# A change to a kernel

A Trainium2 kernel in raw Bass. Each change is traced through the code before it is run; then its result is given, and at the end why.

## The inputs

From the reference program:

~~~python
D_MODEL = 1024
BATCH = 1
SEQ = 256
DEPTH = 2
N_MIXERS = 2
EPS = 1e-6
GLA_HEADS = 4
GLA_DK = D_MODEL // 2 // GLA_HEADS
GLA_DV = D_MODEL // GLA_HEADS
GLA_GATE_RANK = 16
GLA_GATE_NORM = 16.0
GLA_CHUNK = 64
GLA_IN = 2 * GLA_HEADS * GLA_DK + 2 * GLA_HEADS * GLA_DV + GLA_GATE_RANK
MOBA_HEADS = 8
MOBA_HD = D_MODEL // MOBA_HEADS
MOBA_BLOCK = 256
MOBA_TOPK = 3
MOBA_QCHUNK = 64
MOBA_IN = 3 * MOBA_HEADS * MOBA_HD
ROPE_THETA = 10000.0
D_FF = 4 * D_MODEL
N_GLA_LAYERS = (DEPTH + 1) // 2
N_MOBA_LAYERS = DEPTH // 2
kernel_name = "hybrid_gla_moba_adaln_trunk"
_drawn_inputs = setup_inputs
def setup_inputs(seed: int = 0) -> dict:
    key = jax.random.key(seed)
    ks = jax.random.split(key, 20)
    D = D_MODEL
    nrm = lambda k, shape, fan_in: jax.random.normal(k, shape, jnp.float32) * (fan_in ** -0.5)
    x = jax.random.normal(ks[0], (BATCH, SEQ, D), jnp.float32)
    c = jax.random.normal(ks[1], (BATCH, D), jnp.float32)
    positions = jnp.broadcast_to(jnp.arange(SEQ, dtype=jnp.int32), (BATCH, SEQ))
    return {
        "x": x,
        "c": c,
        "positions": positions,
        "ada_w": nrm(ks[2], (DEPTH, D, 6 * D), D),
        "ada_b": 0.01 * jax.random.normal(ks[3], (DEPTH, 6 * D), jnp.float32),
        "norm_mix_g": 1.0 + 0.05 * jax.random.normal(ks[4], (DEPTH, D), jnp.float32),
        "norm_mlp_g": 1.0 + 0.05 * jax.random.normal(ks[5], (DEPTH, D), jnp.float32),
        "gla_w_in": nrm(ks[6], (N_GLA_LAYERS, D, GLA_IN), D),
        "gla_w_gate_up": nrm(ks[7], (N_GLA_LAYERS, GLA_GATE_RANK, GLA_HEADS * GLA_DK), GLA_GATE_RANK),
        "gla_b_gate": 0.01 * jax.random.normal(ks[8], (N_GLA_LAYERS, GLA_HEADS * GLA_DK), jnp.float32),
        "gla_onorm_g": 1.0 + 0.05 * jax.random.normal(ks[9], (N_GLA_LAYERS, GLA_DV), jnp.float32),
        "gla_w_out": nrm(ks[10], (N_GLA_LAYERS, GLA_HEADS * GLA_DV, D), GLA_HEADS * GLA_DV),
        "moba_w_in": nrm(ks[11], (N_MOBA_LAYERS, D, MOBA_IN), D),
        "moba_q_norm_g": 1.0 + 0.05 * jax.random.normal(ks[12], (N_MOBA_LAYERS, MOBA_HD), jnp.float32),
        "moba_k_norm_g": 1.0 + 0.05 * jax.random.normal(ks[13], (N_MOBA_LAYERS, MOBA_HD), jnp.float32),
        "moba_w_out": nrm(ks[14], (N_MOBA_LAYERS, MOBA_HEADS * MOBA_HD, D), MOBA_HEADS * MOBA_HD),
        "mlp_w1": nrm(ks[15], (DEPTH, D, D_FF), D),
        "mlp_w2": nrm(ks[16], (DEPTH, D_FF, D), D_FF),
    }
def setup_inputs(seed=0):
    import zlib
    import numpy as np
    out = dict(_drawn_inputs(seed))
    spreads = {}
    factors = {'gla_b_gate': 8.0, 'moba_q_norm_g': 8.0, 'moba_k_norm_g': 8.0}
    for name, (base, spread) in spreads.items():
        noise = np.random.default_rng([zlib.crc32(name.encode()), seed]).standard_normal(out[name].shape)
        drawn = base * np.exp(spread * noise) if base else spread * noise
        out[name] = __import__('jax').numpy.asarray(drawn.astype(out[name].dtype))
    for name, factor in factors.items():
        out[name] = (out[name] * factor).astype(out[name].dtype)
    return out
~~~

## The kernel

This version passes the check below. Parts that the changes do not touch are left out, as marked.

~~~python
from contextlib import ExitStack
import concourse.bass as bass
from concourse import mybir
F32 = mybir.dt.float32
F32R = mybir.dt.float32r
I32 = mybir.dt.int32
ALU = mybir.AluOpType
ACT = mybir.ActivationFunctionType
X_AXIS = mybir.AxisListType.X
P = 128
TB = 2
COLS = 512
# ... lines 13 to 21 left out
def trunk_kernel(nc, x_d, c_d, pos_d, ada_w, ada_b, mix_g, mlp_g, gla_in, gla_up, gla_bg, gla_og,
                 gla_out, moba_in, moba_qg, moba_kg, moba_out, w1_d, w2_d, eye_d, keep_d, amask_d,
                 restart_d, invf_d, out_d):
    DEPTH, D = mix_g.shape
    KC = D // P
    SEQ = x_d.shape[1]
    RANK, HDK = gla_up.shape[1:]
    DV = gla_og.shape[1]
    GH = gla_out.shape[1] // DV
    DK = HDK // GH
# ... lines 32 to 36 left out
    assert (SEQ, D, DK, HD, DV) == (TB * P, 1024, P, P, 256) and D == 2 * COLS and 2 * GH == MH
# ... lines 38 to 46 left out
    with ctx:
        def sb(name, shape, dt=F32):
            return ctx.enter_context(nc.sbuf_tensor(name, shape, dt))
        def sem(name):
            return ctx.enter_context(nc.semaphore(name))
        w_raw = sb("w_raw", [P, RAW, 2, UNIT])
        w_hi = sb("w_hi", [P, SPLIT, UNIT], F32R)
        w_lo = sb("w_lo", [P, SPLIT, UNIT], F32R)
        ada_raw = sb("ada_raw", [P, 2, KC // 2, COLS])
        ada_acc = sb("ada_acc", [P, ADA_ACC, COLS])
        x = sb("x", [P, TB, D])
        a_hi = sb("a_hi", [P, KC, SEQ], F32R)
        a_lo = sb("a_lo", [P, KC, SEQ], F32R)
        m_hi = sb("m_hi", [P, HC, SEQ], F32R)
        m_lo = sb("m_lo", [P, HC, SEQ], F32R)
        gates = sb("gates", [P, 2, D])
        eye = sb("eye", [P, P])
        keep = sb("keep", [P, P], I32)
        ones = sb("ones", [P, P])
        rows = sb("rows", [P, P])
        cols = sb("cols", [P, P])
        sel = sb("sel", [P, 1])
        c_act = sb("c_act", [P, KC])
        modc = sb("modc", [P, DEPTH, 4, KC])
        stat = sb("stat", [P, 192])
# ... lines 72 to 80 stand in the diff
        ARENA = 14 * K1 + 512
        arena = sb("arena", [P, ARENA])
        def area(at, *shape):
# ... lines 84 to 86 left out
            assert at + n <= ARENA
            v = arena[:, at:at + n]
# ... lines 89 to 94 left out
        hT = area(2 * K1, KC, SEQ)
# ... lines 96 to 102 left out
        g_z = area(6 * K1, GH, SEQ)
        k_tailT = area(6 * K1, GH, SEQ)
        g_t = area(7 * K1, GH, SEQ)
        g_e = area(8 * K1, GH, SEQ)
        att = area(8 * K1, TB, GH, P)
        g_i = area(9 * K1, GH, SEQ)
        k_inv = area(10 * K1, GH, SEQ)
        q_dec = area(11 * K1, GH, SEQ)
        k_tail = area(12 * K1, TB, GH, DK)
        g_s = area(3 * K1, GH, SEQ)
        state = [None, area(7 * K1, GH, DV), area(9 * K1, GH, DV), area(6 * K1, GH, DV)]
        restart = area(12 * K1, GH * NCH, L)
# ... lines 115 to 126 left out
        c_rows = area(2 * K1, P)[0:KC]
        ada_pre = [area((4 + 2 * i) * K1, KC // 2, COLS) for i in range(4)]
        ada_row = [area(13 * K1, 2, COLS)[0:97], area(10 * K1, 2, COLS)[0:97]]
        ps = ctx.enter_context(nc.psum_tensor("ps", [P, 8, COLS], F32))
# ... lines 131 to 136 left out
        vec_in, glr_in, out_sem = sem("vec_in"), sem("glr_in"), sem("out_sem")
        x_in = [sem(f"x_in{i}") for i in range(TB)]
        tab_in, con_in = sem("tab_in"), sem("con_in")
        gb_in = [sem(f"gb_in{i}") for i in range(DEPTH)]
# ... lines 141 to 147 stand in the diff
        row_ok = sem("row_ok")
        col_T = sem("col_T")
        c_in, c_T, c_ok = sem("c_in"), sem("c_T"), sem("c_ok")
# ... lines 151 to 164 left out
        z_p, kT_p, qT_p, kt_p, att_p, u_p, o_p, glr_p = (sem("z_p"), sem("kT_p"), sem("qT_p"), sem("kt_p"),
                                                         sem("att_p"), sem("u_p"), sem("o_p"), sem("glr_p"))
        glr_ok, z_ok, ez_ok, G_ok, eG_ok, kd_ok, qd_ok = (sem("glr_ok"), sem("z_ok"), sem("ez_ok"), sem("G_ok"),
# ... lines 168 to 174 stand in the diff
        s_p, mx_ok, ex_ok, pn_ok, pT_p, pT_ok = (sem("s_p"), sem("mx_ok"), sem("ex_ok"), sem("pn_ok"),
                                                 sem("pT_p"), sem("pT_ok"))
        C_MIX, C_MLP = 0, DEPTH * KC
        C_BG = C_MLP + DEPTH * KC
        C_AB = C_BG + GH
        N_ROWS = C_AB + DEPTH * 4 * KC
# ... lines 181 to 185 left out
        N_PAIRS = [0, 4, 12, 20]
        A_NORM, A_OUT = [0, 8, 16, 28], [4, 24]
        def tile(tb):
            return slice(tb * P, (tb + 1) * P)
# ... lines 190 to 205 left out
        def _(pool):
            def vec(at, n, src):
                nc.gpsimd.dma_start(rows[at:at + n, :], src).then_inc(vec_in, 16)
            vec(C_MIX, DEPTH * KC, mix_g.rearrange("l (k p) -> (l k) p", p=P))
            vec(C_MLP, DEPTH * KC, mlp_g.rearrange("l (k p) -> (l k) p", p=P))
            vec(C_BG, GH, gla_bg[0, :].rearrange("(k p) -> k p", p=P))
            for l in range(DEPTH):
# ... lines 213 to 224 stand in the diff
            nc.gpsimd.dma_start(restart.rearrange("p a b -> p (a b)"), restart_d.to_broadcast([P, GH * SEQ])
                                ).then_inc(con_in, 16)
            nc.gpsimd.dma_start(keep[:, :], keep_d).then_inc(con_in, 16)
            nc.gpsimd.dma_start(onorm[:, :], gla_og.to_broadcast([P, DV])).then_inc(con_in, 16)
            nc.gpsimd.dma_start(amask[:, :], amask_d).then_inc(con_in, 16)
# ... lines 230 to 235 stand in the diff
                                    ).then_inc(ada_sw_in[half], 16)
            for l, first, end in ((0, 5, 12), (1, 0, 7)):
# ... lines 238 to 241 left out
            with pool.Fori(7, 11) as n:
                for half in range(2):
                    pool.wait_ge(ada_pe, 2 * n - 2 * 7 + 8 + half + 1)
# ... lines 245 to 249 left out
        def _(sp):
            def load_ada(b, half):
                if b == 3:
                    sp.wait_ge(ada_pe, half + 1)
# ... lines 254 to 328 left out
        def _(pe):
            mm, tr = nc.tensor.matmul, nc.tensor.transpose
# ... lines 331 to 334 left out
            def project(u0, banks, a_wait=None, side={}):
                for u in range(4):
                    pe.wait_ge(lo_made, u0 + u + 1)
                    if a_wait is not None:
# ... lines 339 to 347 left out
            def project_tiles(u0, banks, a_wait=None, side={}, y_done=False):
                for tb in range(TB):
                    for u in range(4):
                        if tb == 0:
                            pe.wait_ge(lo_made, u0 + u + 1)
                        if a_wait is not None:
# ... lines 354 to 371 left out
            def ada_rows(b, half, bank):
# ... lines 373 to 384 left out
                z.then_inc(ada_pe, 1)
            def ada_cols(i, bank, c0=0):
                pe.wait_ge(row_ok, i + 1)
                for q in range(4):
                    z = mm(ps[:, bank, c0 + q:c0 + q + 1], ada_row[i // 4][:, i % 2, q * P:(q + 1) * P],
                           sel[0:97, :], start=True, stop=True)
                z.then_inc(col_T, 1)
            def fin_gate(b, bank):
                pe.wait_ge(ada_mac, 8 * (ada_turn(b) + 1))
                mm(ps[:, bank, :], ones[:, :], ada_acc[:, acc_slot(b)], start=True, stop=True).then_inc(gate_p, 1)
            def turn_norm(v, tb):
# ... lines 396 to 398 left out
                for k in range(KC):
                    bank, at = chunk_at(v, k)
# ... lines 401 to 403 left out
            def first_norm():
# ... lines 405 to 407 left out
                pe.wait_ge(set_up, 3)
# ... lines 409 to 417 left out
            def turn_o(pair):
                pe.wait_ge(in_out, 10 + 2 * pair)
                pe.wait_ge(ot_ok, pair + 1)
# ... lines 421 to 436 left out
            def mlp(l):
# ... lines 438 to 461 left out
                def down(u0, j, first):
                    for u in range(4):
# ... lines 464 to 466 left out
                        for tb in range(TB):
                            for h in range(2):
                                z = three(ps[:, y_bank(1, h, tb), :], m_hi[:, u, tile(tb)], m_lo[:, u, tile(tb)],
                                          u, slice(h * COLS, (h + 1) * COLS), first and u == 0, False)
# ... lines 471 to 485 left out
                for tb in range(TB if l + 1 < DEPTH else 1):
                    for u in range(4):
# ... lines 488 to 491 left out
                        for h in range(2):
                            z = three(ps[:, y_bank(1, h, tb), :], m_hi[:, u, tile(tb)], m_lo[:, u, tile(tb)],
                                      u, slice(h * COLS, (h + 1) * COLS), False, u == 3)
# ... lines 495 to 504 left out
                for h in range(2 if l + 1 == DEPTH else 0):
                    for u in range(4):
                        z = three(ps[:, y_bank(1, h, 1), :], m_hi[:, u, tile(1)], m_lo[:, u, tile(1)],
                                  u, slice(h * COLS, (h + 1) * COLS), False, u == 3)
                        if h == 1:
                            z.then_inc(unit_used, 1)
                    if h == 0:
# ... lines 512 to 520 stand in the diff
                    for h in range(GH):
                        z = mm(ps[:, h // 2, (h % 2) * SEQ:(h % 2 + 1) * SEQ], glr_up[:, h * DK:(h + 1) * DK],
                               glrT[:, :], start=True, stop=True)
                    z.then_inc(z_p, 1)
                def turn_tok(which, bank, done):
                    for h in range(GH):
# ... lines 527 to 529 left out
                    z.then_inc(done, 1)
                def turn_k():
                    pe.wait_ge(in_out, 2)
                    turn_tok(0, 2, kT_p)
# ... lines 534 to 539 stand in the diff
                    for tb in range(TB):
                        for h in range(GH):
                            z = tr(ps[:, 2 + tb, h * DK:(h + 1) * DK], k_tailT[:, h, tile(tb)], eye[:, :])
                    z.then_inc(kt_p, 1)
                def scores():
                    pe.wait_ge(qd_ok, 1)
                    for tb in range(TB):
                        for h in range(GH):
                            z = mm(ps[:, tb, h * P:(h + 1) * P], k_inv[:, h, tile(tb)], q_dec[:, h, tile(tb)],
                                   start=True, stop=True)
                    z.then_inc(att_p, 1)
                def update(h):
# ... lines 552 to 558 left out
                    for c in range(NCH - 1):
                        q = slice(64 * (c % 2), 64 * (c % 2) + 64)
                        z = mm(ps[:, 2 * (h % 2) + c % 2, (c // 2) * DV:(c // 2 + 1) * DV],
                               k_tail[q, c // 2, h, :], g_v[q, c // 2, h * DV:(h + 1) * DV], start=True, stop=True)
                    z.then_inc(u_p, 1)
                def output(pair):
                    pe.wait_ge(st_ok, 3 + pair)
                    for tb in range(TB):
                        for h in (2 * pair, 2 * pair + 1):
                            o = ps[:, 2 * pair + tb, (h % 2) * DV:(h % 2 + 1) * DV]
                            z = mm(o, att[:, tb, h, :], g_v[:, tb, h * DV:(h + 1) * DV], start=True, stop=True)
                            for c in (2 * tb, 2 * tb + 1):
                                if c == 0:
                                    continue
                                q = slice(64 * (c % 2), 64 * (c % 2) + 64)
                                z = mm(o[q], q_dec[:, h, c * L:(c + 1) * L], state[c][:, h, :],
                                       start=False, stop=True, skip_group_check=True)
                    z.then_inc(o_p, 1)
# ... lines 577 to 585 stand in the diff
                        if n == 0:
                            pe.wait_ge(a_ok, u + 1)
                        if (n, u) == (0, 2):
                            pe.wait_ge(mod_red, 4)
                        for k in range(2):
                            for tb in range(TB):
# ... lines 592 to 608 stand in the diff
                turn_o(0)
                pe.wait_ge(on_ok, 2)
                for i in range(2):
                    fin_gate(4 + i, 2 + i)
            def moba():
# ... lines 614 to 617 left out
                def rows(i, half):
                    if i == 0:
                        pe.wait_ge(set_up, 4)
                    elif half == 0:
                        ada_cols(3 + i, 1, 4 * (i - 1))
# ... lines 623 to 634 left out
                def scores(h):
# ... lines 636 to 640 left out
                    mm(ps[:, h % 2, 0:P], b_qT[:, h, 0:P], b_kT[:, h, 0:P], start=True, stop=True)
                    mm(ps[:, h % 2, P:3 * P], b_qT[:, h, P:2 * P], b_kT[:, h, :], start=True, stop=True
# ... lines 643 to 650 left out
                def values(h):
                    pe.wait_ge(pT_ok, h + 1)
                    o = ps[:, 4 + h // 2, (h % 2) * SEQ:(h % 2 + 1) * SEQ]
                    mm(o, b_v[:, 0, h * HD:(h + 1) * HD], b_pT[:, h % 4, 0:SEQ], start=True, stop=True)
                    z = mm(o[:, P:2 * P], b_v[:, 1, h * HD:(h + 1) * HD], b_pT[:, h % 4, SEQ:3 * P],
# ... lines 656 to 658 left out
                sides = [{}, {0: gate1}] + [{3: (lambda n=n: turn_rot(n))} for n in range(4)]
# ... lines 660 to 686 left out
            tr(ps[:, 4, 0:KC], c_rows[:, :], eye[0:KC, 0:KC]).then_inc(c_T, 1)
# ... lines 688 to 697 left out
        def _(act):
            A = nc.scalar.activation
            steps = [0]
            def link(ins):
                steps[0] += 1
                ins.then_inc(act_step, 1)
                act.wait_ge(act_step, steps[0])
            def hi(u, c, round_):
# ... lines 706 to 709 left out
                A(w_hi[:, c % SPLIT], w_raw[:, c // 2, c % 2], ACT.Copy).then_inc(hi_made, 1)
            def hi_at(u):
                hi(u, u % 8, u // 8)
            def squares(v, tb):
# ... lines 714 to 718 left out
                A(xn[:, tb], x[:, tb], ACT.Square, accum_out=stat[:, S_SS + i:S_SS + i + 1]).then_inc(ss_ok, 1)
                act.wait_ge(ss_ok, i + 1)
                A(stat[:, S_LN + i:S_LN + i + 1], stat[:, S_SS + i:S_SS + i + 1], ACT.Ln, scale=1.0 / D,
                  bias=eps[:, :]).then_inc(ln_ok, 1)
                act.wait_ge(ln_ok, i + 1)
                A(stat[:, S_R0 + i:S_R0 + i + 1], stat[:, S_LN + i:S_LN + i + 1], ACT.Exp, scale=-0.5
                  ).then_inc(r0_ok, 1)
            def modulate(v, ts, i0, quarters=range(4)):
                l, s = v // 2, v % 2
                for q in quarters:
                    act.wait_ge(mod_ok, 2 + v if v else 1 + q // 2)
                    act.wait_ge(xT_ok, i0 + 2 * (q // 2) + 1)
                    k = 2 * q
                    bank, at = chunk_at(v, k)
                    A(hT[:, k, ts], ps[:, bank, at + ts.start:at + ts.stop], ACT.Identity,
                      scale=modc[:, l, 2 * s + 1, k:k + 1], bias=modc[:, l, 2 * s, k:k + 1]).then_inc(hA_ok, 1)
                    act.wait_ge(hA_ok, i0 + q + 1)
                    act.wait_ge(hD_ok, i0 + q + 1)
                    A(a_hi[:, k:k + 2, ts], hT[:, k:k + 2, ts], ACT.Copy).then_inc(ahi_ok, 1)
            def ada_out(i):
                act.wait_ge(ada_pe, 2 * i + 2)
                if i >= 2:
                    act.wait_ge(col_T, i - 1)
                A(ada_row[i // 4][:, i % 2], ps[0:97, (6, 7, 0, 1, 0)[min(i, 4)], :], ACT.Copy).then_inc(row_ok, 1)
            def modulate_tile(v, tb, quarters):
                l, s = v // 2, v % 2
                i0, ts = N_PAIRS[v] + 4 * tb, tile(tb)
                act.wait_ge(mod_ok, 2 + v)
                for q in quarters:
                    act.wait_ge(xT_ok, i0 + 2 * (q // 2) + 2)
                    for k in (2 * q, 2 * q + 1):
                        bank, at = chunk_at(v, k)
                        z = A(hT[:, k, ts], ps[:, bank, at + ts.start:at + ts.stop], ACT.Identity,
                              scale=modc[:, l, 2 * s + 1, k:k + 1], bias=modc[:, l, 2 * s, k:k + 1])
                    z.then_inc(hA_ok, 1)
                    act.wait_ge(hA_ok, i0 + q + 1)
                    A(a_hi[:, 2 * q:2 * q + 2, ts], hT[:, 2 * q:2 * q + 2, ts], ACT.Copy).then_inc(ahi_ok, 1)
            def first_norm():
                for tb in range(TB):
# ... lines 758 to 771 stand in the diff
                for u in range(3):
                    hi_at(u0 + u)
# ... lines 774 to 776 left out
                hi_at(u0 + 3)
                modulate_tile(v, 1, range(4))
            def o_hi(l):
                for q in range(4):
                    act.wait_ge(oT_ok, 4 * l + q + 1)
                    A(a_hi[:, 2 * q:2 * q + 2], ps[:, 4 + q, :], ACT.Copy).then_inc(ahi_ok, 1)
            def read_in(l, n, dst, func=ACT.Copy):
                act.wait_ge(unit_used, FIRST_DONE[n] if l == 0 and n < 2 else mix_base[l] + 4 * n + 4)
                for tb in range(TB):
                    A(dst[tb], ps[:, in_bank(n, tb), :], func).then_inc(in_out, 1)
# ... lines 787 to 796 stand in the diff
                    A(g_i, g_s, ACT.Exp, scale=-1.0 / 16).then_inc(eG_ok, 1)
                    A(g_t, g_t, ACT.Exp, scale=1.0 / 16).then_inc(eG_ok, 1)
                    A(g_e, g_s, ACT.Exp, scale=1.0 / 16).then_inc(eG_ok, 1)
                def tail():
                    act.wait_ge(kt_p, 1)
                    for tb in range(TB):
                        z = A(k_tail[:, tb], ps[:, 2 + tb, :].rearrange("p (h d) -> p h d", h=GH), ACT.Copy)
                    z.then_inc(kt_ok, 1)
                def o_squares(pair):
                    act.wait_ge(o_p, pair + 1)
                    for tb in range(TB):
                        for h in (2 * pair, 2 * pair + 1):
                            j = S_O + 4 * tb + h
                            A(o_tok[:, tb, h * DV:(h + 1) * DV],
                              ps[:, 2 * pair + tb, (h % 2) * DV:(h % 2 + 1) * DV],
                              ACT.Square, accum_out=stat[:, j:j + 1]).then_inc(oss_ok, 1)
                def o_root():
                    act.wait_ge(oss_ok, 8)
                    link(A(stat[:, S_O + 8:S_O + 16], stat[:, S_O:S_O + 8], ACT.Ln, scale=1.0 / DV, bias=eps[:, :]))
                    A(stat[:, S_O + 16:S_O + 24], stat[:, S_O + 8:S_O + 16], ACT.Exp, scale=-0.5).then_inc(or0_ok, 1)
                def silu_set():
                    nc.scalar.preload_act_table_set(SETS_SILU_SIN)
# ... lines 819 to 828 stand in the diff
                    (3, 3): [lambda: read_in(0, 2, [g_v[:, tb, 0:COLS] for tb in range(TB)])],
                    (4, 3): [lambda: read_in(0, 3, [g_v[:, tb, COLS:D] for tb in range(TB)])],
                    (5, 2): [lambda: o_squares(0)],
                    (5, 3): [lambda: o_squares(1), o_root],
                    (6, 0): [silu_set,
# ... lines 834 to 840 stand in the diff
                            t()
                o_hi(0)
                ln_exp_set()
            def moba():
                def stats(n):
# ... lines 846 to 853 left out
                    for tb in range(TB):
                        for h in range(4):
                            j = st + 4 * tb + h
                            z = A(b_sq[:, tb, h * HD:(h + 1) * HD], tok[:, tb, h * HD:(h + 1) * HD],
# ... lines 858 to 860 left out
                    link(A(stat[:, st + 8:st + 16], stat[:, st:st + 8], ACT.Ln, scale=1.0 / HD, bias=eps[:, :]))
                    A(stat[:, st + 16:st + 24], stat[:, st + 8:st + 16], ACT.Exp, scale=-0.5).then_inc(br0_ok, 1)
                def read_rot(n):
                    act.wait_ge(rT_p, n + 1)
                    dst = (b_kT, b_qT)[n % 2]
                    for i in range(2):
                        z = A(dst[:, 4 * (n // 2) + 2 * i:4 * (n // 2) + 2 * i + 2],
                              ps[:, 2 + i, :].rearrange("p (h t) -> p h t", h=2), ACT.Copy)
# ... lines 869 to 872 left out
                for n in range(4):
                    tasks.setdefault((n + 2, 3), []).append(lambda n=n: ada_out(4 + n))
                    tasks.setdefault((n + 1, 3), []).append(lambda n=n: stats(n))
                    tasks.setdefault((n + 3 if n < 3 else 6, 3 if n == 3 else 0), []).append(lambda n=n: read_rot(n))
                tasks[5, 3] = [lambda: read_v(0), lambda: ada_out(7)]
                tasks[(6, 3)] = [lambda: read_v(1), lambda: read_rot(3)]
                tasks[1, 0] = [sines]
                for n in range(1, 7):
                    for u in range(4):
                        hi_at(mix_base[1] + 4 * n + u)
                        for t in tasks.get((n, u), []):
                            t()
                def exps(h):
                    act.wait_ge(mx_ok, 2 * h + 2)
                    for i, (a, b) in enumerate(((0, P), (P, 3 * P))):
                        j = S_MX + 6 * h + i
                        z = A(b_p[:, h % 4, a:b], b_p[:, h % 4, a:b], ACT.Exp, scale=-1.0, bias=stat[:, j:j + 1],
                              accum_out=stat[:, j + 2:j + 3])
                    z.then_inc(ex_ok, 1)
                def read_pT(h):
# ... lines 893 to 895 left out
                    A(b_pT[:, h % 4], ps[:, 2 + h % 2, 0:3 * P], ACT.Copy).then_inc(pT_ok, 1)
# ... lines 897 to 905 left out
            def mlp(l):
                base, m0 = mlp_base[l], l * NJ
                def relus():
                    act.wait_ge(unit_used, base + 4)
                    for tb in range(TB):
                        A(relu[:, tb], ps[:, tb, :], ACT.Relu).then_inc(relu_ok, 1)
                def squares_of(j, b, src):
                    if not (isinstance(j, int) and m0 + j == 0):
                        act.wait_ge(m_ok, 2 * (m0 + j) - 1 + b)
                    A(sq[:, 2 * b:2 * b + 2], src, ACT.Square).then_inc(sq_ok, 1)
# ... lines 916 to 919 left out
                def hidden(j, u_done):
                    act.wait_ge(unit_used, u_done)
                    act.wait_ge(sq_ok, 2 * (m0 + j))
                    for b in range(2):
                        A(relu_c[:, 2 * b:2 * b + 2], ps[:, 2 * b:2 * b + 2, 0:SEQ], ACT.Relu).then_inc(relu_ok, 1)
# ... lines 925 to 946 left out
            def sines():
# ... lines 948 to 950 left out
                A(r_w[:, 4:6, 0:n], r_w[:, 2:4, 0:n], ACT.Sin).then_inc(sc_ok, 1)
# ... lines 952 to 954 left out
            A(c_act[:, :], ps[:, 4, 0:KC], ACT.Silu).then_inc(c_ok, 1)
            nc.scalar.preload_act_table_set(SETS_LN_EXP)
            act.wait_ge(set_up, 2)
# ... lines 958 to 968 left out
        def _(dve):
            V = nc.vector
            steps = [0]
            def link(ins):
                steps[0] += 1
                ins.then_inc(dve_step, 1)
                dve.wait_ge(dve_step, steps[0])
            def lo(u, c):
                dve.wait_ge(hi_made, u + 1)
                V.tensor_tensor(w_lo[:, c % SPLIT], w_raw[:, c // 2, c % 2], w_hi[:, c % SPLIT].bitcast(F32),
                                ALU.subtract).then_inc(lo_made, 1)
            def lo_at(u):
                lo(u, u % 8)
            def ada(b, half, acc=None):
                acc = ada_acc[:, acc_slot(b)] if acc is None else acc
                t = ada_turn(b)
                dve.wait_ge(ada_sw_in[half], 16 * (b - 3))
                raw = ada_raw[:, half]
                for k in range(4):
                    w, s = raw[:, k], c_act[:, 4 * half + k:4 * half + k + 1]
                    if half == 0 and k == 0:
                        z = V.tensor_scalar(acc, w, s, None, ALU.mult)
                    else:
                        dve.wait_ge(ada_mac, 8 * t + 4 * half + k)
                        z = V.scalar_tensor_tensor(acc, w, s, acc, op0=ALU.mult, op1=ALU.add)
                    z.then_inc(ada_mac, 1)
            def first_mods(i, b, bank):
                vec, h = b // 2, slice(4 * (b % 2), 4 * (b % 2) + 4)
                m = modc[:, 0, vec, h]
                dve.wait_ge(col_T, i + 1)
                at = C_AB + vec * KC + h.start
                V.tensor_tensor(m, ps[:, bank, 0:4], cols[:, at:at + 4], ALU.add).then_inc(mod_red, 1)
                if vec == 1:
                    dve.wait_ge(mod_red, i + 1)
                    g = C_MIX + h.start
                    V.scalar_tensor_tensor(m, m, 1.0, cols[:, g:g + 4], op0=ALU.add, op1=ALU.mult
                                           ).then_inc(mod_ok, 1)
            def mods(v, bank):
# ... lines 1007 to 1011 left out
                at = C_AB + (4 * l + 2 * s) * KC
                V.tensor_tensor(modc[:, l, 2 * s:2 * s + 2].rearrange("p a k -> p (a k)"), ps[:, bank, 0:2 * KC],
                                cols[:, at:at + 2 * KC], ALU.add).then_inc(mod_red, 1)
                dve.wait_ge(mod_red, 4 + v)
                g = (C_MLP if s else C_MIX) + l * KC
                m = modc[:, l, 2 * s + 1]
                V.scalar_tensor_tensor(m, m, 1.0, cols[:, g:g + KC], op0=ALU.add, op1=ALU.mult
                                       ).then_inc(mod_ok, 1)
            def gate(i, bank):
# ... lines 1021 to 1023 left out
                V.tensor_tensor(g, ps[:, bank, :], g, ALU.add).then_inc(gate_ok, 1)
            def newton(r, v, b, r0):
                link(V.tensor_tensor(b, v, r0, ALU.mult))
                link(V.tensor_tensor(b, b, r0, ALU.mult))
                link(V.tensor_scalar(b, b, -0.5, 1.5, ALU.mult, ALU.add))
                link(V.tensor_tensor(r, r0, b, ALU.mult))
            def scaled(v, tb):
                i = 2 * v + tb
                dve.wait_ge(ss_ok, i + 1)
                ss, r0, ms, b = [stat[:, a + i:a + i + 1] for a in (S_SS, S_R0, S_V, S_B)]
                link(V.tensor_scalar(ms, ss, 1.0 / D, EPS, ALU.mult, ALU.add))
                dve.wait_ge(r0_ok, i + 1)
# ... lines 1036 to 1042 stand in the diff
                    k = 2 * q + 1
                    bank, at = chunk_at(v, k)
                    dve.wait_ge(xT_ok, i0 + 2 * (q // 2) + 2)
# ... lines 1046 to 1058 stand in the diff
                dve.wait_ge(vec_T, 1)
                V.tensor_copy(cols[:, 0:N_ROWS], ps[:, 5, 0:N_ROWS]).then_inc(vec_ok, 1)
                dve.wait_ge(vec_ok, 1)
                for i in range(2):
                    first_mods(i, ADA_FIRST[i], 4 + i)
# ... lines 1064 to 1072 stand in the diff
            def norm(v):
                l, s = v // 2, v % 2
                u0 = (mix_base, mlp_base)[s][l]
                def low(tb, q):
                    a_low(A_NORM[v] + 4 * tb + q, q, hT[:, 2 * q:2 * q + 2, tile(tb)], tile(tb))
                scaled(v, 0)
                lo_at(u0)
# ... lines 1080 to 1083 left out
                lo_at(u0 + 1)
                low(0, 1)
                lo_at(u0 + 2)
# ... lines 1087 to 1089 left out
                lo_at(u0 + 3)
                for q in range(4):
                    low(1, q)
            def a_low(i, q, src, ts):
                dve.wait_ge(ahi_ok, i + 1)
                V.tensor_tensor(a_lo[:, 2 * q:2 * q + 2, ts], src, a_hi[:, 2 * q:2 * q + 2, ts].bitcast(F32),
                                ALU.subtract).then_inc(a_ok, 1)
            def o_low(l, qs=range(4)):
                for q in qs:
                    a_low(A_OUT[l] + q, q, ps[:, 4 + q, :].rearrange("p (c t) -> p c t", c=2), slice(0, SEQ))
            def residual(mlp_, s, half, tb, last):
                cs = slice(half * COLS, (half + 1) * COLS)
                t = xn[:, tb, cs]
                link(V.tensor_tensor(t, ps[:, y_bank(mlp_, half, tb), :], gates[:, s, cs], ALU.mult))
                z = V.tensor_tensor(x[:, tb, cs], x[:, tb, cs], t, ALU.add)
                if last:
                    z.then_inc(x_new, 1)
            def out_project(l):
                for u in range(4):
                    lo_at(mix_base[l] + 28 + u)
# ... lines 1110 to 1115 left out
                dve.wait_ge(y_ok, 2 * l + 1)
                residual(0, 0, 1, 0, True)
            def gla():
                def logits():
# ... lines 1120 to 1132 stand in the diff
                    G = g_s.rearrange("p h (c i) -> p (h c) i", i=L)
                    V.tensor_tensor(g_t.rearrange("p h (c i) -> p (h c) i", i=L),
                                    G[:, :, L - 1:L].to_broadcast([P, GH * NCH, L]), G, ALU.subtract).then_inc(G_ok, 1)
                def keys():
                    dve.wait_ge(kT_p, 1)
                    dve.wait_ge(eG_ok, 2)
                    for i in range(2):
                        kT = ps[:, 2 + i, :].rearrange("p (h t) -> p h t", h=2)
                        V.tensor_tensor(k_inv[:, 2 * i:2 * i + 2], kT, g_i[:, 2 * i:2 * i + 2], ALU.mult)
                        z = V.tensor_tensor(k_tailT[:, 2 * i:2 * i + 2], kT, g_t[:, 2 * i:2 * i + 2], ALU.mult)
                    z.then_inc(kd_ok, 1)
                def queries():
                    dve.wait_ge(qT_p, 1)
                    dve.wait_ge(eG_ok, 3)
                    V.tensor_copy(dec[:, :, :], g_e.rearrange("p h (c i) -> p h c i", i=L)[:, :, :, L - 1])
                    for i in range(2):
                        qT = ps[:, i, :].rearrange("p (h t) -> p h t", h=2)
# ... lines 1150 to 1158 stand in the diff
                    for tb in range(TB):
                        z = V.copy_predicated(att[:, tb], keep[:, None, :].to_broadcast([P, GH, P]),
                                              ps[:, tb, :].rearrange("p (h q) -> p h q", h=GH))
                    z.then_inc(att_ok, 1)
                def states(h):
                    dve.wait_ge(u_p, h + 1)
                    b = 2 * (h % 2)
                    link(V.tensor_copy(state[1][:, h], ps[:, b, 0:DV]))
                    link(V.scalar_tensor_tensor(state[2][:, h], state[1][:, h], dec[:, h, 1:2], ps[:, b + 1, 0:DV],
                                                op0=ALU.mult, op1=ALU.add))
                    V.scalar_tensor_tensor(state[3][:, h], state[2][:, h], dec[:, h, 2:3], ps[:, b, DV:2 * DV],
                                           op0=ALU.mult, op1=ALU.add).then_inc(st_ok, 1)
                def o_scales():
                    dve.wait_ge(or0_ok, 1)
                    ss, r0, v, b, r = [stat[:, S_O + a:S_O + a + 8] for a in (0, 16, 24, 32, 40)]
                    link(V.tensor_scalar(v, ss, 1.0 / DV, EPS, ALU.mult, ALU.add))
                    newton(r, v, b, r0)
                def normed(pair):
                    r = stat[:, S_O + 40:S_O + 48]
                    for tb in range(TB):
                        for h in (2 * pair, 2 * pair + 1):
                            z = V.scalar_tensor_tensor(o_tok[:, tb, h * DV:(h + 1) * DV],
                                                       ps[:, 2 * pair + tb, (h % 2) * DV:(h % 2 + 1) * DV],
                                                       r[:, 4 * tb + h:4 * tb + h + 1], onorm[:, :],
                                                       op0=ALU.mult, op1=ALU.mult)
                    z.then_inc(on_ok, 1)
                def gated(pair):
                    cs = slice(pair * COLS, (pair + 1) * COLS)
                    dve.wait_ge(in_out, 10 + 2 * pair)
                    dve.wait_ge(on_ok, pair + 1)
                    for tb in range(TB):
# ... lines 1190 to 1204 stand in the diff
                            t()
                        if (n, u) in adas:
                            ada(*adas[n, u])
# ... lines 1208 to 1212 left out
                for half in range(2):
                    ada(9, half)
            def moba():
                def cosines(n):
# ... lines 1217 to 1221 left out
                    for tb in range(TB):
                        V.tensor_tensor(b_t[:, tb].rearrange("p (h d) -> p h d", h=4),
                                        b_tok[n % 2][:, tb].rearrange("p (h d) -> p h d", h=4),
                                        t[:, tb:tb + 1].to_broadcast([P, 4, HD]), ALU.mult).then_inc(dve_step, 1)
                        steps[0] += 1
                def rotate(n):
                    t = tab[:, 1 - n % 2, 1].rearrange("p (a s d) -> p a s d", a=TB, s=2)
                    for tb in range(TB):
                        src = b_tok[n % 2][:, tb].rearrange("p (h s d) -> p h s d", h=4, s=2)
                        dst = b_u[:, tb].rearrange("p (h s d) -> p h s d", h=4, s=2)
                        for s in range(2):
                            z = V.tensor_tensor(dst[:, :, s], src[:, :, 1 - s],
                                                t[:, tb, s:s + 1].to_broadcast([P, 4, HD // 2]), ALU.mult)
                    z.then_inc(tok_used, 1)
                    dve.wait_ge(tok_used, n + 1)
                    link(V.tensor_tensor(b_t, b_t, b_u, ALU.add))
                def scale(n):
# ... lines 1239 to 1241 left out
                    link(V.tensor_scalar(v, ss, 1.0 / HD, EPS, ALU.mult, ALU.add))
# ... lines 1243 to 1245 left out
                    V.tensor_tensor(b_r.rearrange("p a (h d) -> p (a h) d", h=4),
                                    b_t.rearrange("p a (h d) -> p (a h) d", h=4),
                                    r[:, :, None].to_broadcast([P, 8, HD]), ALU.mult).then_inc(rot_ok, 1)
# ... lines 1249 to 1252 left out
                for n in range(4):
                    tasks[n + 2, 0] = [lambda n=n: cosines(n)]
                    tasks[n + 2, 1] = [lambda n=n: rotate(n)]
                    tasks[n + 2, 2] = [lambda n=n: scale(n)]
# ... lines 1257 to 1285 left out
            def mlp(l):
                base, m0 = mlp_base[l], l * NJ
                def hidden(j, used, first=False):
# ... lines 1289 to 1293 left out
                    for b in range(2):
                        dve.wait_ge(mhi_ok, 2 * (m0 + j) + b + 1)
                        V.tensor_tensor(m_lo[:, 2 * b:2 * b + 2], sq[:, 2 * b:2 * b + 2],
                                        m_hi[:, 2 * b:2 * b + 2].bitcast(F32), ALU.subtract).then_inc(m_ok, 1)
# ... lines 1298 to 1382 left out
            V.memset(ones[:, :], 1.0).then_inc(set_up, 1)
# ... lines 1384 to 1386 left out
            z.then_inc(set_up, 1)
            V.memset(ps[:, 6:8, :], 0.0).then_inc(set_up, 1)
# ... lines 1389 to 1403 left out
def kernel(**inputs):
# ... lines 1405 to 1409 left out
    after = i[:, None] <= i[None, :]
# ... lines 1411 to 1432 left out
~~~

## The check

Each version is built for the chip and then run in the instruction-level simulator with its race detector on. The run must end, and the outputs must be finite and agree with the reference within bounds. A version can fail by a data race, a semaphore race, a deadlock, NaN or inf, wrong values, a read of memory that it has not written, or a refusal by the build. The simulator fills memory that was never written with NaN and refuses most reads of bytes that still belong to an earlier tile.

## Change 1, to the kernel above

~~~diff
--- before.py
+++ after.py
@@ -72,9 +72,9 @@
         eps = sb("eps", [P, 1])
         onorm = sb("onorm", [P, DV])
         amask = sb("amask", [P, 3 * P])
-        glr_w = sb("glr_w", [P, KC, RANK])
-        glr_up = sb("glr_up", [RANK, HDK])
-        glrT = sb("glrT", [RANK, SEQ])
+        glr_w = sb("glr_w", [P, KC, 32])
+        glr_up = sb("glr_up", [P, HDK])
+        glrT = sb("glrT", [P, SEQ])
         dec = sb("dec", [P, GH, NCH])
         pos_i = sb("pos_i", [P, TB], I32)
         K1 = 1024
@@ -141,7 +141,7 @@
         hi_made, lo_made = sem("hi_made"), sem("lo_made")
         unit_used = sem("unit_used")
         ada_mac = sem("ada_mac")
-        set_up = sem("set_up")
+        set_up, pool_set = sem("set_up"), sem("pool_set")
         ada_sw_in = [sem(f"ada_sw_in{i}") for i in range(2)]
         ada_pre_in = [sem(f"ada_pre_in{i}") for i in range(4)]
         ada_pe = sem("ada_pe")
@@ -168,7 +168,7 @@
                                                           sem("eG_ok"), sem("kd_ok"), sem("qd_ok"))
         kt_ok, zero_ok, att_ok, st_ok, oss_ok, or0_ok = (sem("kt_ok"), sem("zero_ok"), sem("att_ok"), sem("st_ok"),
                                                          sem("oss_ok"), sem("or0_ok"))
-        on_ok, ot_ok = sem("on_ok"), sem("ot_ok")
+        on_ok, ot_ok, za_ok = sem("on_ok"), sem("ot_ok"), sem("za_ok")
         tok_used, tab_ok = sem("tok_used"), sem("tab_ok")
         bss_ok, br0_ok, rot_ok, rT_p, rT_ok = (sem("bss_ok"), sem("br0_ok"), sem("rot_ok"), sem("rT_p"),
                                                sem("rT_ok"))
@@ -213,12 +213,16 @@
                 for s in range(2):
                     vec(C_AB + (2 * l + s) * 2 * KC, 2 * KC,
                         ada_b[l, 3 * s * D:(3 * s + 2) * D].rearrange("(k p) -> k p", p=P))
+            nc.gpsimd.memset(glr_w[:, :, :], 0.0).then_inc(pool_set, 1)
+            nc.gpsimd.memset(glr_up[:, :], 0.0).then_inc(pool_set, 1)
+            pool.wait_ge(pool_set, 2)
             pool.wait_ge(ada_pe, 4)
             with nc.allow_non_contiguous_dma(reason="sixteen columns"):
-                nc.gpsimd.dma_start(glr_w[:, :, :],
+                nc.gpsimd.dma_start(glr_w[:, :, 0:RANK],
                                     gla_in[0, :, gla_in.shape[2] - RANK:].rearrange("(k p) n -> p k n", p=P)
                                     ).then_inc(glr_in, 16)
-            nc.gpsimd.dma_start(glr_up[:, :], gla_up[0]).then_inc(glr_in, 16)
+            for k in range(4):
+                nc.gpsimd.dma_start(glr_up[32 * k:32 * k + RANK, :], gla_up[0]).then_inc(glr_in, 16)
             for half in range(2):
                 pool.wait_ge(ada_pe, 6 + half + 1)
                 nc.gpsimd.dma_start(ada_raw[:, half], ada_part(4, half)).then_inc(ada_sw_in[half], 16)
@@ -230,6 +234,9 @@
             for s in range(2):
                 nc.gpsimd.dma_start(gates[:, s], ada_b[0:1, (3 * s + 2) * D:(3 * s + 3) * D].to_broadcast([P, D])
                                     ).then_inc(gb_in[0], 16)
+            pool.wait_ge(ada_pe, 8)
+            pool.wait_ge(qd_ok, 1)
+            nc.gpsimd.memset(att[:, :, :, :], 0.0).then_inc(zero_ok, 1)
             def load(l, n, half):
                 src = ada_w[l, half * 4 * P:(half + 1) * 4 * P, bass.ds(n * COLS, COLS)]
                 nc.gpsimd.dma_start(ada_raw[:, half], src.rearrange("(k p) n -> p k n", p=P)
@@ -512,9 +519,10 @@
                         z.then_inc(y_ok, 1)
             def gla():
                 def glr():
-                    pe.wait_ge(glr_in, 32)
+                    pe.wait_ge(glr_in, 80)
                     for k in range(KC):
-                        z = mm(ps[0:RANK, 0, 0:SEQ], glr_w[:, k, :], hT[:, k, :], start=k == 0, stop=k == KC - 1)
+                        j = k % 4
+                        z = mm(ps[32 * j:32 * j + 32, 0, 0:SEQ], glr_w[:, k, :], hT[:, k, :], start=k < 4, stop=k >= 4)
                     z.then_inc(glr_p, 1)
                 def logits():
                     pe.wait_ge(glr_ok, 1)
@@ -534,6 +542,7 @@
                 def turn_q():
                     pe.wait_ge(in_out, 4)
                     pe.wait_ge(z_ok, 1)
+                    pe.wait_ge(za_ok, GH)
                     turn_tok(1, 0, qT_p)
                 def turn_tail():
                     pe.wait_ge(kd_ok, 1)
@@ -577,9 +586,8 @@
                 def second_rows(i):
                     for half in range(2):
                         ada_rows(ADA_FIRST[i], half, i - 2)
-                def second_cols():
-                    for i in range(2, 4):
-                        ada_cols(i, i - 2)
+                def second_cols(i):
+                    ada_cols(i, i - 2)
                 def first_blocks(sides):
                     for s, (n, u) in enumerate(FIRST):
                         pe.wait_ge(lo_made, mix_base[0] + s + 1)
@@ -592,17 +600,19 @@
                                 z = three(ps[:, in_bank(n, tb), :], a_hi[:, 2 * u + k, tile(tb)],
                                           a_lo[:, 2 * u + k, tile(tb)], s % SPLIT, slice(k * COLS, (k + 1) * COLS),
                                           u == 0 and k == 0, u == 3 and k == 1)
+                            if (s, k) in sides:
+                                sides[s, k]()
                         z.then_inc(unit_used, 1)
-                        if s in sides:
-                            sides[s]()
+                        if (s, 2) in sides:
+                            sides[s, 2]()
                 sides = [None, None,
                          {0: turn_k, 1: turn_q, 3: turn_tail},
                          {0: scores, 2: lambda: update(0), 3: lambda: update(1)},
                          {0: lambda: update(2), 1: lambda: update(3), 2: lambda: output(0), 3: lambda: output(1)},
                          {}]
                 pe.wait_ge(mod_red, 2)
-                first_blocks({1: lambda: second_rows(2), 3: lambda: (second_rows(3), second_cols()),
-                              5: glr, 6: logits})
+                first_blocks({(1, 2): lambda: second_rows(2), (2, 2): lambda: second_rows(3),
+                              (3, 0): lambda: (second_cols(2), second_cols(3)), (5, 2): glr, (6, 2): logits})
                 for n in range(2, 6):
                     pe.wait_ge(in_out, 2 * (n - 1))
                     project(mix_base[0] + 4 * n, (in_bank(n, 0), in_bank(n, 1)), None, sides[n])
@@ -758,14 +768,18 @@
                     squares(0, tb)
                 for i in range(2):
                     ada_out(i)
-                for u in range(2):
-                    hi_at(u)
-                modulate(0, slice(0, SEQ), 0, range(2))
+                for q in range(2):
+                    hi_at(q)
+                    modulate(0, slice(0, SEQ), 0, (q,))
                 for u in range(2, 4):
                     hi_at(u)
-                for i in range(2, 4):
-                    ada_out(i)
+                ada_out(2)
+                for u in range(4, 6):
+                    hi_at(u)
+                ada_out(3)
                 modulate(0, slice(0, SEQ), 0, range(2, 4))
+                for u in range(6, 8):
+                    hi_at(u)
             def norm(v):
                 u0 = (mix_base, mlp_base)[v % 2][v // 2]
                 squares(v, 0)
@@ -787,10 +801,15 @@
             def gla():
                 def glr():
                     act.wait_ge(glr_p, 1)
-                    A(glrT[:, :], ps[0:RANK, 0, 0:SEQ], ACT.Copy).then_inc(glr_ok, 1)
+                    A(glrT[:, :], ps[:, 0, 0:SEQ], ACT.Copy).then_inc(glr_ok, 1)
                 def softplus():
-                    act.wait_ge(z_ok, 1)
-                    link(A(g_t, g_t, ACT.Exp))
+                    act.wait_ge(z_p, 1)
+                    for h in range(GH):
+                        z = A(g_t[:, h], ps[:, h // 2, (h % 2) * SEQ:(h % 2 + 1) * SEQ], ACT.Abs,
+                              bias=cols[:, C_BG + h:C_BG + h + 1])
+                        z.then_inc(za_ok, 1)
+                    act.wait_ge(za_ok, GH)
+                    link(A(g_t, g_t, ACT.Exp, scale=-1.0))
                     A(g_t, g_t, ACT.Ln, bias=1.0).then_inc(ez_ok, 1)
                 def decays():
                     act.wait_ge(G_ok, 1)
@@ -819,10 +838,10 @@
                 def ln_exp_set():
                     nc.scalar.preload_act_table_set(SETS_LN_EXP)
                 def k_in():
+                    glr()
                     read_in(0, 0, [g_tok[:, 0, tb] for tb in range(TB)])
-                    glr()
                 tasks = {
-                    (2, 1): [k_in],
+                    (2, 0): [k_in],
                     (2, 2): [softplus],
                     (2, 3): [lambda: read_in(0, 1, [g_tok[:, 1, tb] for tb in range(TB)]), decays],
                     (3, 2): [tail],
@@ -834,7 +853,7 @@
                              lambda: read_in(0, 4, [silu_r[:, tb, 0:COLS] for tb in range(TB)], ACT.Silu)],
                     (6, 2): [lambda: read_in(0, 5, [silu_r[:, tb, COLS:D] for tb in range(TB)], ACT.Silu)],
                 }
-                for n in range(1, 7):
+                for n in range(2, 7):
                     for u in range(4):
                         hi_at(mix_base[0] + 4 * n + u)
                         for t in tasks.get((n, u), []):
@@ -1036,7 +1055,7 @@
                 link(V.scalar_tensor_tensor(b, r0, ms, r0, op0=ALU.mult, op1=ALU.mult))
                 link(V.tensor_scalar(b, b, -0.5, 1.5, ALU.mult, ALU.add))
                 V.tensor_scalar(xn[:, tb], x[:, tb], r0, b, ALU.mult, ALU.mult).then_inc(xn_ok, 1)
-            def modulate(v, ts, i0, a0, quarters=range(4), after=None):
+            def modulate(v, ts, i0, a0, quarters=range(4), before=None):
                 l, s = v // 2, v % 2
                 dve.wait_ge(mod_ok, 2 + v if v else 1 + quarters[0] // 2)
                 def odd(q):
@@ -1046,13 +1065,12 @@
                     V.tensor_scalar(hT[:, k, ts], ps[:, bank, at + ts.start:at + ts.stop],
                                     modc[:, l, 2 * s + 1, k:k + 1], modc[:, l, 2 * s, k:k + 1],
                                     ALU.mult, ALU.add).then_inc(hD_ok, 1)
-                odd(quarters[0])
                 for q in quarters:
-                    if q + 1 in quarters:
-                        odd(q + 1)
+                    odd(q)
+                for q in quarters:
+                    if before is not None:
+                        before(q)
                     a_low(a0 + q, q, hT[:, 2 * q:2 * q + 2, ts], ts)
-                    if after is not None:
-                        after(q)
             def first_norm():
                 for tb in range(TB):
                     scaled(0, tb)
@@ -1064,9 +1082,13 @@
                 modulate(0, slice(0, SEQ), 0, 0, range(2), lo_at)
                 for u in range(2, 4):
                     lo_at(u)
+                for u in range(4, 6):
+                    lo_at(u)
                 for i in range(2, 4):
                     first_mods(i, ADA_FIRST[i], i - 2)
                 modulate(0, slice(0, SEQ), 0, 0, range(2, 4))
+                for u in range(6, 8):
+                    lo_at(u)
             def zero_rows():
                 dve.wait_ge(a_ok, A_NORM[2] + 8)
                 V.memset(ps[:, 0, :], 0.0).then_inc(set_up, 1)
@@ -1120,13 +1142,13 @@
                     dve.wait_ge(z_p, 1)
                     for h in range(GH):
                         z = V.tensor_scalar(g_z[:, h], ps[:, h // 2, (h % 2) * SEQ:(h % 2 + 1) * SEQ],
-                                            cols[:, C_BG + h:C_BG + h + 1], None, ALU.add)
-                    link(z)
-                    V.scalar_tensor_tensor(g_t, g_z, -1.0, g_z, op0=ALU.mult, op1=ALU.min).then_inc(z_ok, 1)
+                                            cols[:, C_BG + h:C_BG + h + 1], 0.0, ALU.add, ALU.min)
+                    z.then_inc(z_ok, 1)
                 def cumulate():
+                    dve.wait_ge(z_ok, 1)
                     dve.wait_ge(ez_ok, 1)
                     dve.wait_ge(con_in, 64)
-                    link(V.scalar_tensor_tensor(g_z, g_z, 0.0, g_t, op0=ALU.min, op1=ALU.subtract))
+                    link(V.tensor_tensor(g_z, g_z, g_t, ALU.subtract))
                     flat = "p h t -> p (h t)"
                     link(V.tensor_tensor_scan(g_s.rearrange(flat), restart.rearrange("p a b -> p (a b)"),
                                               g_z.rearrange(flat), 0.0, ALU.mult, ALU.add))
@@ -1150,9 +1172,6 @@
                         z = V.scalar_tensor_tensor(q_dec[:, 2 * i:2 * i + 2], qT, float(DK) ** -0.5,
                                                    g_e[:, 2 * i:2 * i + 2], op0=ALU.mult, op1=ALU.mult)
                     z.then_inc(qd_ok, 1)
-                def zero():
-                    dve.wait_ge(qd_ok, 1)
-                    V.memset(att[:, :, :, :], 0.0).then_inc(zero_ok, 1)
                 def masked():
                     dve.wait_ge(zero_ok, 1)
                     dve.wait_ge(att_p, 1)
@@ -1190,15 +1209,16 @@
                         z = V.tensor_tensor(o_tok[:, tb, cs], o_tok[:, tb, cs], silu_r[:, tb, cs], ALU.mult)
                     z.then_inc(ot_ok, 1)
                 tasks = {
-                    (2, 1): [logits], (2, 2): [cumulate], (2, 3): [keys], (3, 1): [queries, zero],
+                    (2, 1): [logits], (2, 2): [cumulate], (2, 3): [keys], (3, 1): [queries],
                     (3, 3): [masked], (4, 1): [lambda: states(0)], (4, 2): [lambda: states(1)],
                     (5, 0): [lambda: states(2)], (5, 1): [lambda: states(3)],
                     (5, 3): [o_scales, lambda: normed(0)],
                     (6, 0): [lambda: normed(1), lambda: gated(0)],
                 }
-                slots = [(1, 3), (2, 0), (3, 0), (3, 1), (3, 2), (3, 3), (4, 0), (4, 2), (5, 0), (5, 2)]
-                adas = {at: (4 + i // 2, i % 2) for i, at in enumerate(slots)}
-                for n in range(1, 7):
+                slots = [(2, 0), (3, 1), (3, 2), (4, 0), (4, 2), (4, 3), (5, 0), (5, 2), (6, 1)]
+                ada(4, 0)
+                adas = {at: (4 + (i + 1) // 2, (i + 1) % 2) for i, at in enumerate(slots)}
+                for n in range(2, 7):
                     for u in range(4):
                         lo_at(mix_base[0] + 4 * n + u)
                         for t in tasks.get((n, u), []):
~~~

### Trace

1. Hunks in order.
   - `glr_w` becomes [P, KC, 32]; `glr_up` and `glrT` take 128 partitions.
   - New semaphores `pool_set` and `za_ok`.
   - Pool clears `glr_w` and `glr_up`, and loads `glr_up` four times.
   - Pool takes over the memset of `att` and its `zero_ok`.
   - PE `glr` uses four quadrants of bank 0 and waits for 80.
   - `turn_q` waits for `za_ok`.
   - `second_rows` and `second_cols` move inside `first_blocks`.
   - ACT `first_norm` makes hi 0 to 7; `glr` copies 128 partitions; `softplus` reads banks 0 and 1 with Abs.
   - `k_in` moves to (2, 0), and the ACT loop starts at n = 2.
   - DVE `modulate` does both odd chunks first, and lo 4 to 7 move into `first_norm`.
   - DVE `logits` and `cumulate` are rewritten, `zero` goes, and the `ada` slots move.

2. Space: `glr_w` grows from 8·16·4 = 512 to 1024 bytes per partition. The other two already reserved their bytes on every partition. The growth is small.

3. Is every byte of `glr_w` and `glr_up` defined? Pool clears both and waits for `pool_set` 2. The DMAs then fill columns 0:16 and rows 32k to 32k+15. `glr_in` receives 16 + 4·16 = 80, and PE waits for exactly 80. Only the full count is awaited.

4. `glr` by hand: k=0 writes partitions 0:32 with start, k=3 writes 96:128 with start, k=4 adds into 0:32, and k=7 adds into 96:128 with stop. A start clears only the quadrants it writes, so the four groups are independent. The PSUM page allows different column tiles in one bank. Weight columns 16 to 31 are zero, so all 128×256 words of the later ACT copy are written and finite. `logits` then contracts 128 rows: four partial sums against four copies of `glr_up`, zero between. The total equals the old product.

5. Bank 0 before `glr`: `ada_cols(2, 0)` writes it after `row_ok` 3, and `first_mods(2)` reads it. Block (0, 2) waits for `mod_red` 4. It comes after s=3, where the columns are made, and `glr` after s=5 needs all of `hT`. The FIRST list is unseen; a valid order of the n=0 blocks puts (0, 3) at or before s=5.

6. Can the new order deadlock?
   - ACT: hi0, q0, hi1, q1, hi2, hi3, `ada_out(2)` (`ada_pe` 6), hi4, hi5, `ada_out(3)` (`ada_pe` 8).
   - PE gives 6 after s=1 and 8 after s=2, then waits for `row_ok` 4 inside s=3.
   - With four SPLIT slots, hi4 and hi5 would need units 1 and 2, both finished before that. SPLIT and the waits of `hi` are left out.
   - DVE does odd(0) and odd(1) before lo0, so the `hD_ok` 1 and 2 waits of ACT are met. lo4 and lo5 need `hi_made` 5 and 6, which ACT reaches without them. No cycle appears.

7. The side at (3, 0) runs between k=0 and k=1 of an open accumulation. Its starts touch banks 0 and 1. Since `glr` and the side rows use these banks beside the projection, the projection's own banks are elsewhere. The `z` of the projection is local, so `unit_used` still rides on its last matmul.

8. ACT at (2, 0): `glr` waits for `glr_p`, given after s=5, and then `read_in` waits for FIRST_DONE. PE needs `glr_ok` only after s=6. This order is met.

9. `att` memset on Pool: `att` shares 8·K1 to 9·K1 with `g_e`. The last reader is `queries`, whose final instruction gives `qd_ok`; the DVE queue is strict FIFO. Pool waits for it, and `masked` waits for `zero_ok`. The loads for row block 5 now follow `qd_ok`. On DVE, `queries` at (3, 1) precedes `ada(5, 0)` in that slot, so Pool is released first.

10. `ada` schedule: `ada(4, 0)` comes before the loop, then slot 0 gives (4, 1), slot 1 gives (5, 0), and slot 8 at (6, 1) gives (8, 1). That makes ten halves, as before. `ada(4, 0)` needs the load after `ada_pe` 7, given after s=2. No hang follows.

11. Arithmetic of the gate: DVE makes min(z+b, 0); ACT makes |z+b|, then exp(-|z+b|), then ln(1 + that). The difference is log sigmoid, as before. The ScalarE page lists Abs in every table set. `cols` was written before `vec_ok`, and the chain through `mod_red` and `z_p` reaches ACT.

12. Who orders the two readers of the logits? ACT `softplus` has `act.wait_ge(z_p, 1)` and reads `ps[:, h // 2, (h % 2) * SEQ:...]`. DVE `logits` has `dve.wait_ge(z_p, 1)` and reads the same expression into `g_z`. For h = 0 and 1 both read bank 0, and for h = 2 and 3 both read bank 1, across all four quadrants. ACT does not wait for `z_ok` before Abs, and DVE does not wait for `za_ok`.

13. Could timing separate them? DVE reaches `logits` after lo(9). ACT reaches `softplus` after hi(10), which may still be running while PE does the four logit matmuls. Both can be parked on `z_p` and start together on h=0 in bank 0. The PSUM page states that ScalarE reading with VectorE reading in one bank × quadrant raises PSUM_COLLISION and mostly returns wrong data. Before the change ACT `softplus` read only `g_t`, behind `z_ok`, so only DVE read these banks here.

14. Elsewhere the code separates such reads. The `xT_ok` counts differ for even chunks (ACT) and odd chunks (DVE), which suggests separate banks, though `chunk_at` is unseen. `a_low` follows `ahi_ok`. The new pair has no such separation. The later write is covered: `turn_q` waits for both `z_ok` and `za_ok` before bank 0 is rewritten.

15. Weighing: the quadrant split, zero fill, counts and `att` handover close on printed lines, and the printed part of the reordered blocks shows no cycle. The one open place is the unordered pair of reads of banks 0 and 1 by ACT and DVE after `z_p`. It conflicts by the bank rule, though both accesses are reads, so a detector that ignores read pairs would let it through. The forecast is a PSUM bank conflict at the first logits read, with real doubt.

Verdict before the run: it fails with a data race (chance of passing: 48 in 100).

### Result

The version failed with a data race.

~~~text
PsumBankConflict: PSUM bank conflict (core 0): Activation READ(ps) and the earlier DVE READ(ps) both use PSUM bank 0, partitions 0-31, and nothing orders them: the earlier instruction is DVE instruction #51 and engine Activation is only synchronized with DVE instructions through #38.
Prior Instruction I-3745 : DVE TensorScalarPtr out=[dt.float32@arena_set+6400:[[14848, 128], [1, 256]]] in=[dt.float32@ps_set+256:[[4096, 128], [1, 256]], dt.float32@cols_set+33:[[128, 128], [1, 1]], 0] op0=AluOpType.add reverse0=False op1=AluOpType.min reverse1=False apply_transpose=False is_tensor_scalar_addr=False is_scalar_tensor_tensor=False is_tensor_tensor_scan=False negate_second_output=False 
Current Instruction I-2818 : ACT Activation wait:S[z_p]>=1 out=[dt.float32@arena_set+7168:[[14848, 128], [1, 256]]] in=[dt.float32@ps_set:[[4096, 128], [1, 256]], dt.float32@cols_set+32:[[128, 128], [1, 1]], 1, 0] func=ActivationFunctionType.Abs  update:S[za_ok]++1
~~~

## Trying a fix

Steps 12 and 13 found it: DVE instruction #51 is `logits` at h = 1 (`ps` offset 256, `cols` 33), the Activation instruction is Abs at h = 0 in bank 0, and ACT is synchronized only through #38. Abs must wait for `z_ok`, after all four DVE reads; that covers bank 1 too.

~~~diff
--- before.py
+++ after.py
@@ -804,5 +804,5 @@
                     A(glrT[:, :], ps[:, 0, 0:SEQ], ACT.Copy).then_inc(glr_ok, 1)
                 def softplus():
-                    act.wait_ge(z_p, 1)
+                    act.wait_ge(z_ok, 1)
                     for h in range(GH):
                         z = A(g_t[:, h], ps[:, h // 2, (h % 2) * SEQ:(h % 2 + 1) * SEQ], ACT.Abs,
~~~

`z_ok` rises on the last of the four DVE reads, after `z_p`, so Abs still follows the matmuls. `logits` does not depend on `softplus`, and `turn_q` still waits for both readers, so no cycle appears. No count or space changes. The remaining doubt is a later fault, in the `att` handover on Pool or the moved `ada` slots, which the first stop may have hidden; the printed waits there close. Chance of passing: 88 in 100.

The patched version passed the check.

The run confirms that one wait on `z_ok` clears the conflict and that the check finds no later fault; the patched version was not run on a chip. The patch cures the fault with more order than needed: Abs on bank 0 also waits for the reads of bank 1, so ACT and DVE cannot take different banks side by side. "the printed waits there close" rests partly on a guess: the loads for the `ada` slots include left-out lines.

## Why change 1 failed

The case is decided by the rule that two engines may not access one PSUM bank × quadrant together, even when both only read different columns. The Trainium skill's page "PSUM — Partial Sum Buffer" names ScalarE-read with VectorE-read, mostly with wrong data on overlap. Such an overlap would be expected to raise `PSUM_COLLISION` on a chip, where this version was not run. Before the change, `softplus` on ACT read only `g_t` in SBUF, behind `z_ok`.

The trace in hindsight. Steps 12 and 13 decided it, and both hold. The result settles step 15's doubt, "a detector that ignores read pairs would let it through": this one reports two reads.

The counts hold: `glr_in` 16 + 4·16 = 80; ten `ada` halves, one plus nine slots.

Step 5 rested on the unseen FIRST list, step 6 on unseen SPLIT and `hi` waits, step 7 on an inference about `in_bank`, and step 14 on unseen `chunk_at`. The patched version keeps those lines and passes, which speaks for them in the simulator only.

To carry over. When a change lets a second engine access a PSUM bank that another engine uses, check that some wait orders the two in each bank × quadrant that they share, even if both only read and touch different columns.
